# Last expert pair: gather, transposes and activation turn interleaved into the up products, finer final down-weight pieces, and the last output store split over two queues

A Trainium2 kernel in raw Bass, reviewed for correctness before it was run.

## The reference

~~~python
import math
import jax, jax.numpy as jnp
from jax import lax
import numpy as np
D_MODEL = 1024
BATCH = 1
SEQ = 256
DEPTH = 1
CONV_WIDTH = 512
CONV_K = 3
N_HEADS = 8
HEAD_DIM = 64
V_DIM = 2 * HEAD_DIM
ATTN_QK = N_HEADS * 2 * HEAD_DIM
ATTN_V = N_HEADS * V_DIM
Q_BLOCK = 128
N_BUCKETS = 32
MAX_DISTANCE = 128
N_EXPERTS = 32
TOP_K = 4
D_EXPERT = D_MODEL
SWIGLU_ALPHA = 1.702
SWIGLU_LIMIT = 7.0
MOE_BLOCK = 256
D_IN = 3 * CONV_WIDTH + 2 * ATTN_QK + ATTN_V + 2 * D_MODEL
EPS = 1e-6
kernel_name = "hybrid_conv_diffattn_moe_adaln_block"
def rmsnorm(x, g):
    xf = x.astype(jnp.float32)
    r = xf * lax.rsqrt(jnp.mean(xf * xf, axis=-1, keepdims=True) + EPS)
    return (r * g.astype(jnp.float32)).astype(x.dtype)
def t5_bucket(dist):
    max_exact = N_BUCKETS // 2
    d = jnp.maximum(dist, 1).astype(jnp.float32)
    large = max_exact + (jnp.log(d / max_exact) / math.log(MAX_DISTANCE / max_exact)
                         * (N_BUCKETS - max_exact)).astype(jnp.int32)
    large = jnp.minimum(large, N_BUCKETS - 1)
    return jnp.where(dist < max_exact, dist, large)
def causal_dwconv(u, w, b):
    S = u.shape[1]
    up = jnp.pad(u, ((0, 0), (CONV_K - 1, 0), (0, 0)))
    y = b
    for j in range(CONV_K):
        y = y + up[:, j:j + S] * w[j]
    return y
def diff_attention(q, k, v, lam, rel_table):
    B, S = q.shape[0], q.shape[1]
    nb = S // Q_BLOCK
    scale = HEAD_DIM ** -0.5
    k_pos = jnp.arange(S, dtype=jnp.int32)
    neg = jnp.finfo(jnp.float32).min
    qb = q.reshape(B, nb, Q_BLOCK, N_HEADS, 2, HEAD_DIM).transpose(1, 0, 2, 3, 4, 5)
    def block(args):
        q_blk, i = args
        q_pos = i * Q_BLOCK + jnp.arange(Q_BLOCK, dtype=jnp.int32)
        rel = q_pos[:, None] - k_pos[None, :]
        bias = rel_table[t5_bucket(jnp.maximum(rel, 0))]
        bias = bias.transpose(2, 0, 1).astype(jnp.float32)
        logits = jnp.einsum('bqhmd,bkhmd->bmhqk', q_blk, k,
                            preferred_element_type=jnp.float32) * scale + bias
        logits = jnp.where(rel >= 0, logits, neg)
        probs = jax.nn.softmax(logits, axis=-1)
        attn = probs[:, 0] - lam * probs[:, 1]
        return jnp.einsum('bhqk,bkhe->bqhe', attn.astype(v.dtype), v)
    out = lax.map(block, (qb, jnp.arange(nb, dtype=jnp.int32)))
    return out.transpose(1, 0, 2, 3, 4).reshape(B, S, N_HEADS, V_DIM)
def token_mixer(h, w_in, conv_w, conv_b, w_out_conv, lam, lam_init, subln_g, w_o_attn, rel_table, w_merge):
    B, S, _ = h.shape
    proj = jnp.einsum('bsd,de->bse', h, w_in)
    cuts = [CONV_WIDTH, 2 * CONV_WIDTH, 3 * CONV_WIDTH,
            3 * CONV_WIDTH + ATTN_QK, 3 * CONV_WIDTH + 2 * ATTN_QK,
            3 * CONV_WIDTH + 2 * ATTN_QK + ATTN_V,
            3 * CONV_WIDTH + 2 * ATTN_QK + ATTN_V + D_MODEL]
    cb, cc, cu, q, k, v, ga, gb = jnp.split(proj, cuts, axis=-1)
    y_a = jnp.einsum('bsc,cd->bsd', cb * causal_dwconv(cc * cu, conv_w, conv_b), w_out_conv)
    q = q.reshape(B, S, N_HEADS, 2, HEAD_DIM)
    k = k.reshape(B, S, N_HEADS, 2, HEAD_DIM)
    v = v.reshape(B, S, N_HEADS, V_DIM)
    o = diff_attention(q, k, v, lam, rel_table)
    o = rmsnorm(o, subln_g) * (1.0 - lam_init)
    y_b = jnp.einsum('bse,ed->bsd', o.reshape(B, S, ATTN_V), w_o_attn)
    merged = jax.nn.sigmoid(ga) * y_a + jax.nn.sigmoid(gb) * y_b
    return jnp.einsum('bsd,de->bse', merged, w_merge)
def moe(h, w_router, b_router, w_gate_up, b_gate_up, w_down, b_down):
    B, S, D = h.shape
    n = B * S
    hf = h.reshape(n, D)
    logits = jnp.dot(hf, w_router, preferred_element_type=jnp.float32) + b_router.astype(jnp.float32)
    top_logits, top_idx = lax.top_k(logits, TOP_K)
    top_w = jax.nn.softmax(top_logits, axis=-1)
    a = n * TOP_K
    flat_e = top_idx.reshape(a).astype(jnp.int32)
    flat_t = jnp.repeat(jnp.arange(n, dtype=jnp.int32), TOP_K)
    flat_w = top_w.reshape(a)
    order = jnp.argsort(flat_e)
    se, st, sw = flat_e[order], flat_t[order], flat_w[order]
    counts = jnp.bincount(flat_e, length=N_EXPERTS).astype(jnp.int32)
    padded = (counts + MOE_BLOCK - 1) // MOE_BLOCK * MOE_BLOCK
    start = jnp.cumsum(counts) - counts
    pend = jnp.cumsum(padded)
    pstart = pend - padded
    dest = pstart[se] + jnp.arange(a, dtype=jnp.int32) - start[se]
    n_blocks = -(-a // MOE_BLOCK) + N_EXPERTS
    rows = n_blocks * MOE_BLOCK
    row_tok = jnp.zeros((rows,), jnp.int32).at[dest].set(st)
    row_w = jnp.zeros((rows,), jnp.float32).at[dest].set(sw)
    block_e = jnp.minimum(jnp.searchsorted(pend, jnp.arange(n_blocks, dtype=jnp.int32) * MOE_BLOCK,
                                           side='right'), N_EXPERTS - 1).astype(jnp.int32)
    def expert_block(args):
        tok, wts, e = args
        xb = hf[tok]
        gu = jnp.dot(xb, w_gate_up[e]) + b_gate_up[e]
        glu = jnp.minimum(gu[:, ::2], SWIGLU_LIMIT)
        lin = jnp.clip(gu[:, 1::2], -SWIGLU_LIMIT, SWIGLU_LIMIT)
        act = glu * jax.nn.sigmoid(SWIGLU_ALPHA * glu) * (lin + 1.0)
        y = jnp.dot(act, w_down[e]) + b_down[e]
        return y.astype(jnp.float32) * wts[:, None]
    yb = lax.map(expert_block, (row_tok.reshape(n_blocks, MOE_BLOCK),
                                row_w.reshape(n_blocks, MOE_BLOCK), block_e))
    out = jnp.zeros((n, D), jnp.float32).at[row_tok].add(yb.reshape(rows, D))
    return out.astype(h.dtype).reshape(B, S, D)
def setup_inputs(seed: int = 0) -> dict:
    key = jax.random.key(seed)
    ks = jax.random.split(key, 32)
    f32 = jnp.float32
    L = DEPTH
    def nrm(k, shape, scale):
        return jax.random.normal(k, shape, f32) * scale
    return {
        'x': nrm(ks[0], (BATCH, SEQ, D_MODEL), 1.0),
        'c': nrm(ks[1], (BATCH, D_MODEL), 1.0),
        'w_ada': nrm(ks[2], (L, D_MODEL, 6 * D_MODEL), 0.5 * D_MODEL ** -0.5),
        'b_ada': nrm(ks[3], (L, 6 * D_MODEL), 0.02),
        'norm1_g': 1.0 + nrm(ks[4], (L, D_MODEL), 0.02),
        'norm2_g': 1.0 + nrm(ks[5], (L, D_MODEL), 0.02),
        'w_in': nrm(ks[6], (L, D_MODEL, D_IN), D_MODEL ** -0.5),
        'conv_w': nrm(ks[7], (L, CONV_K, CONV_WIDTH), CONV_K ** -0.5),
        'conv_b': nrm(ks[8], (L, CONV_WIDTH), 0.02),
        'w_out_conv': nrm(ks[9], (L, CONV_WIDTH, D_MODEL), CONV_WIDTH ** -0.5),
        'lambda_q1': nrm(ks[10], (L, HEAD_DIM), 0.1),
        'lambda_k1': nrm(ks[11], (L, HEAD_DIM), 0.1),
        'lambda_q2': nrm(ks[12], (L, HEAD_DIM), 0.1),
        'lambda_k2': nrm(ks[13], (L, HEAD_DIM), 0.1),
        'subln_g': 1.0 + nrm(ks[14], (L, V_DIM), 0.02),
        'w_o_attn': nrm(ks[15], (L, ATTN_V, D_MODEL), ATTN_V ** -0.5),
        'w_merge': nrm(ks[16], (L, D_MODEL, D_MODEL), D_MODEL ** -0.5),
        'w_router': nrm(ks[17], (L, D_MODEL, N_EXPERTS), D_MODEL ** -0.5),
        'b_router': nrm(ks[18], (L, N_EXPERTS), 0.01),
        'w_gate_up': nrm(ks[19], (L, N_EXPERTS, D_MODEL, 2 * D_EXPERT), D_MODEL ** -0.5),
        'b_gate_up': nrm(ks[20], (L, N_EXPERTS, 2 * D_EXPERT), 0.02),
        'w_down': nrm(ks[21], (L, N_EXPERTS, D_EXPERT, D_MODEL), D_EXPERT ** -0.5),
        'b_down': nrm(ks[22], (L, N_EXPERTS, D_MODEL), 0.02),
        'rel_bias_table': nrm(ks[23], (N_BUCKETS, N_HEADS), 0.5),
        'normf_g': 1.0 + nrm(ks[24], (D_MODEL,), 0.02),
    }
def reference(x, c, w_ada, b_ada, norm1_g, norm2_g, w_in, conv_w, conv_b, w_out_conv,
              lambda_q1, lambda_k1, lambda_q2, lambda_k2, subln_g, w_o_attn, w_merge,
              w_router, b_router, w_gate_up, b_gate_up, w_down, b_down, rel_bias_table, normf_g):
    for l in range(DEPTH):
        mod = jnp.dot(jax.nn.silu(c), w_ada[l]) + b_ada[l]
        sh1, sc1, g1, sh2, sc2, g2 = jnp.split(mod[:, None, :], 6, axis=-1)
        lam_init = 0.8 - 0.6 * math.exp(-0.3 * l)
        lam = (jnp.exp(jnp.sum(lambda_q1[l].astype(jnp.float32) * lambda_k1[l].astype(jnp.float32)))
               - jnp.exp(jnp.sum(lambda_q2[l].astype(jnp.float32) * lambda_k2[l].astype(jnp.float32)))
               + lam_init)
        h = rmsnorm(x, norm1_g[l]) * (1.0 + sc1) + sh1
        x = x + g1 * token_mixer(h, w_in[l], conv_w[l], conv_b[l], w_out_conv[l], lam, lam_init,
                                 subln_g[l], w_o_attn[l], rel_bias_table, w_merge[l])
        h = rmsnorm(x, norm2_g[l]) * (1.0 + sc2) + sh2
        x = x + g2 * moe(h, w_router[l], b_router[l], w_gate_up[l], b_gate_up[l], w_down[l], b_down[l])
    return rmsnorm(x, normf_g)
_drawn_inputs = setup_inputs
def setup_inputs(seed=0):
    import zlib
    import numpy as np
    out = dict(_drawn_inputs(seed))
    spreads = {}
    factors = {'norm1_g': 4.313,
     'norm2_g': 27.712,
     'conv_b': 57.152,
     'lambda_q1': 200.0,
     'lambda_q2': 200.0,
     'subln_g': 179.748,
     'b_router': 56.64,
     'b_gate_up': 64.0,
     'b_down': 200.0,
     'normf_g': 24.77,
     'lambda_k2': 6.813,
     'rel_bias_table': 7.046}
    for name, (base, spread) in spreads.items():
        noise = np.random.default_rng([zlib.crc32(name.encode()), seed]).standard_normal(out[name].shape)
        drawn = base * np.exp(spread * noise) if base else spread * noise
        out[name] = __import__('jax').numpy.asarray(drawn.astype(out[name].dtype))
    for name, factor in factors.items():
        out[name] = (out[name] * factor).astype(out[name].dtype)
    return out
~~~

## The kernel before

This version passed the check below.

Parts that the change does not touch are left out, as marked.

~~~python
import math
from contextlib import ExitStack
import numpy as np
import concourse.bass as bass
from concourse import mybir
F32 = mybir.dt.float32
F32R = mybir.dt.float32r
I32 = mybir.dt.int32
ALU = mybir.AluOpType
ACT = mybir.ActivationFunctionType
AX = mybir.AxisListType.X
P = 128
D = 1024
S = 256
KD = D // P
T = S // P
CONV = 512
KC = CONV // P
H = 8
HD = 64
VD = 2 * HD
NB = 32
MAX_DISTANCE = 128
E = 32
TOPK = 4
F = 1024
CAP = 64
LIMIT = 7.0
ALPHA = 1.702
EPS = 1e-6
LAM_INIT = 0.8 - 0.6 * math.exp(-0.3 * 0)
MASKED = -3.0e38
TAKEN = 3.0e38
SLOT = 2048
NSLOT = 6
UP_SLOTS = 4
TWICE = 4
ROUNDS = -(-S // CAP)
CATCH_UP = 8
LAST_PIECES = [((0, 4), (4, 6), (6, 8)), ((0, 2), (2, 4), (4, 6), (6, 7), (7, 8))]
V_G1, V_CB, V_CW, V_SUB, V_C = 0, 8, 12, 24, 25
NVEC = 33
K_OF = [slice(0, 2), slice(2, 4), slice(4, 8)]
FOURS = [slice(k, 4 * P, 4) for k in range(4)]
M_SH1, M_SC1, M_SH2, M_SC2 = 0, 8, 24, 32
C_ID, C_TRI, C_ONE, C_IOTA, C_THR, C_PAIR, C_FOUR, C_QUAD = 0, 128, 256, 384, 448, 452, 454, 455
NCONST = 455 + 32
NSMALL = 1300
Q0, K0, V0, Q1, K1, V1, CB, CC, CU, GA0, GA1, GB0, GB1, OC0, OC1, WO0, WO1, MG0, MG1 = range(19)
PANEL_COL = {CB: 0, CC: 512, CU: 1024, Q0: 1536, Q1: 2048, K0: 2560, K1: 3072, V0: 3584, V1: 4096,
             GA0: 4608, GA1: 5120, GB0: 5632, GB1: 6144}
CHUNKS = [(p, j) for j in range(2) for p in (Q0, K0, V0)]
CHUNKS += [(p, j) for p in range(Q1, 19) for j in range(1 if p in (OC0, OC1) else 2)]
CHUNK_NO = {pj: n for n, pj in enumerate(CHUNKS)}
LAST_CHUNK = {p: CHUNK_NO[(p, 0 if p in (OC0, OC1) else 1)] for p in range(19)}
ADA_AT = {7 + k: ("ada", 1, k) for k in range(KD)}
ADA_AT.update({3 + k if k < 4 else 10 + 2 * k: ("ada", 2, k) for k in range(KD)})
ADA_ADDED = {2 + k if k < 4 else 8 + 2 * k: k for k in range(KD)}
ADA_SUMMED = 23
STREAM = []
# ... lines 61 to 64 left out
STAGE, WIDE, WIDE_UNTIL = 3, 5, 16
BUFFER, BEFORE, USES = {}, {}, {}
# ... lines 67 to 69 left out
for _n in range(len(STREAM)):
    _wide = _wide and not (STREAM[_n][0] == "w" and STREAM[_n][1] > WIDE_UNTIL)
    _b = min(range(WIDE if _wide else STAGE), key=lambda b: _last.get(b, -1))
    if STREAM[_n][0] == "ada" and not _wide:
        _b = WIDE - 1
    BEFORE[_n] = _last.get(_b)
    _last[_b] = _n
    _uses[_b] += 1
    BUFFER[_n], USES[_n] = _b, _uses[_b]
BIAS_AFTER = 2
STAGE_ORDER = sorted(range(STAGE), key=lambda b: _last[b])
STAGE_LAST = [STREAM[_last[b]][1] for b in STAGE_ORDER]
AFTER = {7: [("att", 0)], 8: [("att", 1)], 9: [("att", 2)], 10: [("att", 3)], 11: [("att", 4)], 12: [("att", 5)],
         13: [("att", 6)], 14: [("att", 7)], 15: [("att", 8)], 16: [("att", 9)], 17: [("att", 10)],
         20: [("modt", 0)], 25: [("modt", 1)], 26: [("modt", 2)], 27: [("modt", 3)]}
LATE_LOADS = 24
CONV_TAPS, CONV_HI, CONV_LO, ROUTER_WEIGHTS, ROUTER_BIAS, BDOWN_SCALED = (17, 19, 21), 23, 24, 26, 28, 29
EARLY = {11: 2, 28: 0, 33: 1}
REST = [6, 3, 4, 5, 7, 8, 9]
# ... lines 89 to 105 left out
def block_kernel(nc, x, c, w_ada, b_ada, norm1_g, norm2_g, w_in, conv_w, conv_b, w_out_conv,
# ... lines 107 to 109 left out
    with ExitStack() as ctx:
        base = [(nc.sbuf_base + 31) // 32 * 32]
        def region(cols):
            cols = -(-cols // 8) * 8
            base[0] += 4 * cols
            return base[0] - 4 * cols
        def at(name, offset, cols, dt=F32):
            return nc.alloc_sbuf_tensor_at(name, [P, cols], dt, offset=offset)
        def sb(name, cols):
            return at(name, region(cols), cols)
        def sem(name):
            return ctx.enter_context(nc.semaphore(name))
        x_sb = sb("x_sb", T * D)[:, :].rearrange("p (t n) -> p t n", t=T)
        o_xn = region(2048)
        r_xn = at("r_xn", o_xn, 2048)
# ... lines 125 to 255 left out
        ps = ctx.enter_context(nc.psum_tensor("ps", [P, 8, 512], F32))
        scratch = nc.dram_tensor("bias_rows", (H, 384), F32, kind="Internal").ap()
# ... lines 258 to 309 left out
        def slot(j, parity):
            return NSLOT + j if j < TWICE and parity else j
        def wait_up(eng, j, m, parity, last):
            if last:
                eng.wait_ge(last_landed[TWICE * parity + j], 16)
# ... lines 315 to 356 left out
        def _(sp):
            def load_slot(j, e, parity, last=False):
                n = slot(j, parity)
                if j >= TWICE:
# ... lines 361 to 377 left out
            for t in range(T):
                sp.dma_start(x_sb[:, t, :], x_dram[t]).then_inc(x_landed, 16)
            sp.dma_start(cst[:, :], consts).then_inc(rows_landed, 16)
            def ada_quarter(q):
# ... lines 382 to 411 left out
            for n, what in enumerate(STREAM):
# ... lines 413 to 418 left out
                buf, landed, _ = front_chunk(n)
                if BEFORE[n] is not None:
                    wait_front_used(sp, STREAM[BEFORE[n]])
                if what[0] == "ada":
# ... lines 423 to 429 left out
                sp.dma_start(dst, front_source(what, 1)).then_inc(landed, 16)
                early = EARLY.get(what[1]) if what[0] == "w" else None
                if early == 2:
                    sp.wait_ge(x_turned, 1)
# ... lines 434 to 438 left out
                elif early == 1:
                    wait_product(sp, OC1, 1)
                    wait_evacuated(sp, OC1, 1)
                    sp.wait_ge(gates_ready, 2)
                if early is not None:
                    load_slot(early, 0, 0)
            for n in REST:
# ... lines 446 to 459 left out
            sp.wait_ge(routed, 1)
            final = sp.value_load(last_pair[0:1, 0:1], min_val=E // 2 - 1, max_val=ROUNDS * E // 2 - 1)
            ahead_of_final = sp.value_load(last_pair[0:1, 1:2], min_val=E // 2 - 2, max_val=ROUNDS * E // 2 - 2)
            def rest_of_next(i, parity):
                for j in range(TWICE, NSLOT):
# ... lines 465 to 468 left out
                    load_slot(j, (i + 1) % E, 1 - parity)
            def first_of_second(i, parity, last=False):
                some_of_second(i, parity, 0, TWICE, last)
            def blocks_of_second(i, parity):
                for b in range(2):
                    sp.wait_ge(up_used, UP_SLOTS * i + 2 * b + 2)
                    load_block(b, (i + 2) % E, parity)
            def some_of_second(i, parity, first, end, last=False):
                for j in range(first, end):
                    sp.wait_ge(up_used, UP_SLOTS * i + (j + 1))
                    load_slot(j, (i + 2) % E, parity, last)
            for p in range(2):
                first_of_second(p, p)
# ... lines 482 to 495 left out
            def last_down(p):
                for n, (first, end) in enumerate(LAST_PIECES[p]):
                    j = first // 4
                    if p == 0:
                        sp.wait_ge(down_used, 4 * ahead_of_final + 2 + j + 1)
                    else:
                        sp.wait_ge(up_used, 2 * UP_SLOTS * final + j + 1)
                    cols = slice(D * (first - 4 * j), D * (end - 4 * j))
                    rows_of = w_down[0, (2 * final + p) % E, 4 * P * j:4 * P * j + 4 * P, :]
                    src = rows_of.rearrange("(p k) n -> p (k n)", k=4)[:, cols]
                    dst = expert[UP_SLOTS + j if p == 0 else j]
                    sp.dma_start(dst[:, cols], src).then_inc(piece_landed[p][n], 16)
            rest_of_next(2 * ahead_of_final, 0)
            for p in range(2):
                first_of_second(2 * ahead_of_final + p, p, True)
            for p in range(2):
                last_down(p)
            for half in range(2):
                cols = slice(512 * half, 512 * half + 512)
                sp.wait_ge(y0_out, half + 1)
                sp.dma_start(out_dram[0, :, cols], x_sb[:, 0, cols]).then_inc(stored, 16)
            for half in range(2):
                cols = slice(512 * half, 512 * half + 512)
                sp.wait_ge(y1_out, half + 1)
                sp.dma_start(out_dram[1, :, cols], x_sb[:, 1, cols]).then_inc(stored, 16)
            sp.wait_ge(stored, 16 * 2 * T)
        @block.gpsimd
        def _(pool):
            own = Steps(pool, pool_step)
            def root(dst, src, n, t=0):
                w = slice(t, t + src.shape[1])
                own.done(nc.gpsimd.tensor_scalar(padded[:, w], src, 1.0 / n, EPS, ALU.mult, ALU.add))
                own.wait()
                return nc.gpsimd.tensor_tensor(dst, padded[:, w], minus_half[:, w], ALU.pow)
            def root_of_halves(t):
                own.done(nc.gpsimd.tensor_tensor(stat[:, 4 + t:5 + t], stat[:, 4 + t:5 + t], stat[:, 6 + t:7 + t],
                                                 ALU.add))
                own.wait()
                return root(stat[:, 2 + t:3 + t], stat[:, 4 + t:5 + t], D, t)
            nc.gpsimd.memset(r_work[:, 0:1024], 0.0).then_inc(bada_cleared, 1)
            nc.gpsimd.memset(r_bada[:, 512:2048], 0.0).then_inc(bada_cleared, 1)
            own.done(nc.gpsimd.memset(minus_half, -0.5))
            pool.wait_ge(sumsq, 2)
# ... lines 539 to 559 left out
        def _(pe):
# ... lines 561 to 592 left out
            def ada_quarter_chunk(q, c):
                if c == 0 and q == 0:
                    pe.wait_ge(c_ready, 1)
                elif c == 0:
# ... lines 597 to 633 left out
            keep_warm(1)
            def product_pass(n, step):
                if step == 0:
                    pe.wait_ge(h_hi_ready, (1, 2, 2, 4)[n])
                    pe.wait_ge(hi_ready, n + 1)
                    if n < 2:
                        pe.wait_ge(xT_act, 2)
                        pe.wait_ge(xT_dve, 2)
                elif step == 1:
                    pe.wait_ge(h_lo_ready, min(n, 2) + 1)
                else:
                    pe.wait_ge(lo_ready, n + 1)
                w_part = (w_hi, w_hi, w_lo)[step][n % 2]
                x_part = (x_hi, x_lo, x_hi)[step]
                for q in range(2):
                    for blk in range(2 if n == 3 else 4):
                        for k in range(4 if n == 3 else 2):
# ... lines 651 to 656 left out
                            m = pe.matmul(ps[:, bank, side * S:side * S + S], w_slice, x_slice,
                                          start=(n == 0 and step == 0 and side == 0 and k == 0),
                                          stop=(n == 3 and step == 2 and side == 1 and k == 3),
                                          skip_group_check=True)
# ... lines 661 to 710 left out
            def attention(n):
# ... lines 712 to 733 left out
                if 2 <= n <= H + 1:
# ... lines 735 to 742 left out
                    pe.matmul(ps[:, 5, P:S], pT[:, P:S], v_sb[:, 0, cols], start=True, stop=False)
                    pe.matmul(ps[:, 5, P:S], pT[:, S:S + P], v_sb[:, 1, cols], start=False,
                              stop=True).then_inc(pv_done, 1)
                if 3 <= n <= H + 2:
# ... lines 747 to 770 left out
            def turn_x1(half, t):
                pe.wait_ge(x1_ready, 2 * half + t + 1)
                for k in range(4):
                    mm = pe.transpose(ps[:, 2 + 2 * t + half, k * P:k * P + P],
                                      x_sb[:, t, 512 * half:512 * half + 512][:, FOURS[k]], ident)
                mm.then_inc(x1_turned, 1)
            def route(half, t):
                if half and t:
                    pe.wait_ge(x1T_dve, 1)
                else:
# ... lines 781 to 786 left out
            for n in range(len(CHUNKS)):
                if n in ADA_AT and ADA_AT[n][1] == 1:
                    ada_chunk(*ADA_AT[n][1:])
                if n == 2:
# ... lines 791 to 803 left out
                elif n in (1, 3):
                    for step in range(3):
                        product_pass(n, step)
                else:
                    product(n)
                if n == ADA_SUMMED:
                    ada_sum()
                for kind, step in AFTER.get(n, []):
                    if kind == "att":
                        attention(step)
                    else:
                        mod_step(step)
                if n == ROUTER_BIAS:
                    pe.wait_ge(wra_ready, 1)
# ... lines 818 to 825 left out
            def start_sum(t, half):
                pe.matmul(ps[:, 4 + 2 * t + half, :], ident, x_sb[:, t, 512 * half:512 * half + 512],
                          start=True, stop=False, skip_group_check=True)
            start_sum(0, 0)
# ... lines 830 to 833 left out
            def gate_up_bias(i, parity):
                pe.wait_ge(gu_free, i + 1)
                pe.wait_ge(sel_ready, i + 1)
                for g in range(2):
                    for j in range(2):
                        rows_of = slice(64 * g + 32 * j, 64 * g + 32 * j + 32)
                        pe.matmul(ps[CAP * g:CAP * g + CAP, j, :], sel[parity][rows_of], bgu[rows_of, :],
                                  start=True, stop=False)
# ... lines 842 to 849 left out
            pe.matmul(ps[:, 3, 0:E], ones, mask[:, 1, :], start=False, stop=True).then_inc(pos_done, 1)
            def gather():
                for t in range(T):
                    for half in range(2):
                        mm = pe.matmul(ps[CAP * half:CAP * half + CAP, 2, :], g_hot[:, t, :],
                                       x_sb[:, t, 512 * half:512 * half + 512], start=(t == 0), stop=(t == T - 1))
                mm.then_inc(gathered, 1)
            def turn_gathered(i):
                pe.wait_ge(gathered_read, i + 1)
                for q in range(4):
                    mm = pe.transpose(ps[:, 2, q * P:q * P + P], g_rows[:, FOURS[q]], ident)
                mm.then_inc(gather_done, 1)
            start_sum(1, 0)
            pe.wait_ge(hot_ready, 1)
            gather()
            start_sum(1, 1)
            turn_gathered(0)
            pe.wait_ge(wp_ready, 1)
            pe.wait_ge(routed, 1)
            for t in range(T):
                mm = pe.transpose(ps[:, 3, S + t * P:S + t * P + P], wp[:, t, :], ident)
            mm.then_inc(wp_turned, 1)
            def scatter(weights, end):
                for t in range(T):
                    for half in range(2):
                        rows_of = slice(CAP * half, CAP * half + CAP)
                        mm = pe.matmul(ps[:, 4 + 2 * t + half, :], weights[rows_of, t * P:t * P + P], y2[rows_of, :],
                                       start=False, stop=end, skip_group_check=True)
                        if end:
                            mm.then_inc(last_scatter, 1)
            final = pe.value_load(last_pair[0:1, 0:1], min_val=E // 2 - 1, max_val=ROUNDS * E // 2 - 1)
            def up_product(i, p, m, last):
                pe.wait_ge(xg_ready, 2 * i + 1)
                for k in range(KD):
                    if k == 2:
                        pe.wait_ge(xg_ready, 2 * i + 2)
                        pe.wait_ge(wp_ready, i + 2)
                        for t in range(T):
                            mm = pe.transpose(ps[:, 2, t * P:t * P + P], wp[:, t, :], ident)
                        mm.then_inc(wp_turned, 1)
                    if k % 2 == 0:
                        wait_up(pe, k // 2, m, p, last)
                    buf = expert[slot(k // 2, p)]
                    for j in range(2):
                        for g in range(2):
                            col = 2048 * (k % 2) + 1024 * g + 512 * j
                            mm = pe.matmul(ps[CAP * g:CAP * g + CAP, j, :], xg[:, 2 * (k % 4) + k // 4, :],
                                           buf[:, col:col + 512], start=False, stop=(k == KD - 1))
                    if k % 2 == 1:
                        mm.then_inc(up_used, 1)
            def down_rows(turned, bank, q, buf):
                g, ch = q // 4, q % 4
                for half in range(2):
                    col = 1024 * ch + 512 * half
                    mm = pe.matmul(ps[CAP * half:CAP * half + CAP, bank, :], turned[:, ch, CAP * g:CAP * g + CAP],
                                   buf[:, col:col + 512], start=(q == 0), stop=(q == F // P - 1))
                if ch == 3:
                    mm.then_inc(down_used, 1)
            def turn_act(i, bank):
                pe.wait_ge(act_ready, i + 1)
                for q in range(4):
                    mm = pe.transpose(ps[:, bank, q * P:q * P + P], act_sb[:, q * P:q * P + P], ident)
                mm.then_inc(act_turned, 1)
            def next_tokens(i):
                pe.wait_ge(hot_ready, i + 1)
                pe.wait_ge(st_ready, i + 1)
                gather()
            def pair(m):
                for p in range(2):
                    i = 2 * m + p
                    up_product(i, p, m, False)
                    pe.wait_ge(st_ready, i + 1)
                    pe.wait_ge(y_ready, i + 1)
                    scatter(st[1 - p], False)
                    next_tokens(i + 1)
                    turn_act(i, 3)
                    turn_gathered(i + 1)
                    pe.wait_ge(aT_ready, i + 1)
                    for q in range(F // P):
                        if q % 4 == 0:
                            wait_down(pe, UP_SLOTS + q // 4, i)
                        down_rows(aT, 3, q, expert[UP_SLOTS + q // 4])
                    gate_up_bias(i + 1, 1 - p)
            def last_down_pieces(p, first_piece, end_piece):
                turned, bank = ((aT, 3), (aT_last, 0))[p]
                for n in range(first_piece, end_piece):
                    pe.wait_ge(piece_landed[p][n], 16)
                    for q in range(*LAST_PIECES[p][n]):
                        down_rows(turned, bank, q, expert[(UP_SLOTS if p == 0 else 0) + q // 4])
            with pe.Fori(0, final) as m:
                pair(m)
            up_product(2 * final, 0, final, True)
            pe.wait_ge(st_ready, 2 * final + 1)
            pe.wait_ge(y_ready, 2 * final + 1)
            scatter(st[1], False)
            next_tokens(2 * final + 1)
            turn_act(2 * final, 3)
            turn_gathered(2 * final + 1)
            gate_up_bias(2 * final + 1, 1)
            up_product(2 * final + 1, 1, final, True)
            pe.wait_ge(aT_ready, 2 * final + 1)
            last_down_pieces(0, 0, 1)
            pe.wait_ge(st_ready, 2 * final + 3)
            turn_act(2 * final + 1, 2)
            last_down_pieces(0, 1, len(LAST_PIECES[0]))
            pe.wait_ge(aT_ready, 2 * final + 2)
            last_down_pieces(1, 0, 1)
            pe.wait_ge(y_ready, 2 * final + 2)
            scatter(st[0], False)
            last_down_pieces(1, 1, len(LAST_PIECES[1]))
            pe.wait_ge(last_rows, 1)
            scatter(st[1], True)
        @block.scalar
        def _(act):
            own = Steps(act, act_step)
            act.dma_start(rows[V_C:V_C + KD, :], c[0].rearrange("(k n) -> k n", n=P)).then_inc(rows_landed, 16)
            act.dma_start(rows[V_G1:V_G1 + KD, :], norm1_g[0].rearrange("(k n) -> k n", n=P)).then_inc(rows_landed, 16)
            act.dma_start(rows[V_CB:V_CB + KC, :], conv_b[0].rearrange("(k n) -> k n", n=P)).then_inc(rows_landed, 16)
# ... lines 968 to 970 left out
            for t in range(T):
                act.wait_ge(x_landed, 16 * T)
                act.activation(xn[:, t, :], x_sb[:, t, :], ACT.Square, accum_out=stat[:, t:t + 1]).then_inc(sumsq, 1)
            act.wait_ge(vec_ready, 1)
            act.activation(csig, vecT[:, V_C:V_C + KD], ACT.Sigmoid).then_inc(csig_ready, 1)
# ... lines 976 to 1049 left out
            for n, (p, j) in enumerate(CHUNKS):
# ... lines 1051 to 1071 left out
                if n == BIAS_AFTER:
                    act.wait_ge(bias_out, 16)
                    act.wait_ge(ada_used, 5)
                    act.dma_start(bias_t, dap(scratch, 0, [[1, P], [384, H], [1, S]])).then_inc(bias_back, 16)
                for kind, step in AFTER.get(n, []):
                    if kind == "att":
                        attention(step)
                if n == CONV_HI:
                    act.wait_ge(conv_ready, 1)
                    act.wait_ge(scores_done, H)
                    act.activation(b_hi, bT, ACT.Copy).then_inc(conv_hi, 1)
                if n == LATE_LOADS:
# ... lines 1084 to 1088 left out
                    for half in range(2):
                        act.dma_start(y2[CAP * half:CAP * half + E, :],
                                      b_down[0, :, 512 * half:512 * half + 512]).then_inc(late_landed, 16)
                if p in (WO0, WO1) and n == LAST_CHUNK[p]:
                    for q in (2 * (p == WO1), 2 * (p == WO1) + 1):
                        act.wait_ge(m_ready, q + 1)
# ... lines 1095 to 1097 left out
            for half in range(2):
                for t in range(T):
                    act.wait_ge(x1_ready, 2 * half + t + 1)
                    if half or t:
                        act.wait_ge(x1_sumsq, 2 * half + t)
                    act.activation(junk2, x_sb[:, t, 512 * half:512 * half + 512], ACT.Square,
                                   accum_out=stat[:, 4 + 2 * half + t:5 + 2 * half + t]).then_inc(x1_sumsq, 1)
                    if not (half and t):
                        act.wait_ge(x1_turned, 2 * half + t + 1)
                        act.activation(x1T[:, 4 * half:4 * half + 4, t * P:t * P + P],
                                       ps[:, 2 + 2 * t + half, :].rearrange("p (k n) -> p k n", k=4),
                                       ACT.Copy).then_inc(x1T_ready, 1)
            for t in range(T):
                act.wait_ge(lg_ready, 1)
                act.activation(ex[:, t, :], lg[t][:, 0:E], ACT.Exp, bias=ntop[:, t:t + 1]).then_inc(ex_ready, 1)
            def read_gathered(i):
                act.wait_ge(gathered, i + 1)
                act.activation(g_rows, ps[:, 2, :], ACT.Copy).then_inc(gathered_read, 1)
            read_gathered(0)
            act.dma_start(nfb, dap(normf_g, 0, [[0, P], [1, D]])).then_inc(nf_landed, 16)
            act.wait_ge(routed, 1)
            final = act.value_load(last_pair[0:1, 0:1], min_val=E // 2 - 1, max_val=ROUNDS * E // 2 - 1)
            def pair(m, last):
                for p in range(2):
                    i = 2 * m + p
                    act.wait_ge(glu_ready, i + 1)
                    act.activation(sig, glu, ACT.Sigmoid, scale=ALPHA).then_inc(sig_ready, 1)
                    if not (last and p == 1):
                        read_gathered(i + 1)
                    act.wait_ge(act_turned, i + 1)
                    dst, bank = (aT_last, 2) if last and p == 1 else (aT, 3)
                    act.activation(dst, ps[:, bank, :].rearrange("p (c n) -> p c n", c=4),
                                   ACT.Copy).then_inc(aT_ready, 1)
            with act.Fori(0, final) as m:
                pair(m, False)
            pair(final, True)
            for t in range(T):
                act.wait_ge(last_scatter, 2 * t + 2)
                if t:
                    act.wait_ge(fin_sumsq, t)
                act.activation(r_cu[:, 0:D], ps[:, 4 + 2 * t:6 + 2 * t, :].rearrange("p b n -> p (b n)"), ACT.Square,
                               accum_out=stat[:, 4 + t:5 + t]).then_inc(fin_sumsq, 1)
            act.wait_ge(fin_gain, 1)
            act.wait_ge(r_fin_made, 1)
            for half in range(2):
                cols = slice(512 * half, 512 * half + 512)
                act.activation(x_sb[:, 0, cols], x_sb[:, 0, cols], ACT.Copy, scale=stat[:, 2:3]).then_inc(y0_out, 1)
        @block.vector
        def _(v):
            own = Steps(v, dve_step)
            def normalise(dst, src, r):
                return v.tensor_scalar(dst, src, r, None, ALU.mult)
            v.wait_ge(vec_turned, 1)
            v.tensor_copy(vecT, ps[:, 7, 0:NVEC]).then_inc(vec_ready, 1)
            v.wait_ge(csig_ready, 1)
            own.done(v.tensor_tensor(csig, csig, vecT[:, V_C:V_C + KD], ALU.mult))
            own.wait()
            v.tensor_copy(cs32, csig.unsqueeze(2).broadcast_to([P, KD, 32])).then_inc(c_ready, 1)
            v.wait_ge(r_x_ready, 1)
            for t in range(T):
                normalise(xn[:, t, :], x_sb[:, t, :], stat[:, 2 + t:3 + t]).then_inc(xn_ready, 1)
            v.wait_ge(lam_landed, 64)
            lam = lam_rows.rearrange("p (a b) n -> p a b n", b=2)
            own.done(v.tensor_tensor(lam[:, :, 0, :], lam[:, :, 0, :], lam[:, :, 1, :], ALU.mult))
            own.wait()
            v.tensor_reduce(lam_s[:, 0:2], lam[:, :, 0, :], AX, ALU.add).then_inc(lam_exp, 1)
# ... lines 1164 to 1226 left out
            def split(n):
                v.wait_ge(hi_ready, n + 1)
                src = front_chunk(STREAM.index(("w", n)))[0][:, :].rearrange("p (k n) -> p k n", k=4)
                v.tensor_tensor(w_lo[n % 2], src, w_hi[n % 2], ALU.subtract).then_inc(lo_ready, 1)
            def attention(n, between):
                if n < H:
                    v.wait_ge(scores_done, n + 1)
# ... lines 1234 to 1243 left out
                    v.tensor_reduce(neg_max[:, 2:4], logit[:, :, P:P + S], AX, ALU.max,
                                    negate=True).then_inc(scores_read, 1)
                between()
                if 3 <= n <= H + 2:
                    h = n - 3
# ... lines 1249 to 1253 left out
                if n < H:
# ... lines 1255 to 1258 left out
                    own.wait()
                    segs = (slice(0, P), slice(P, P + S))
                    for b in range(2):
                        own.done(v.tensor_scalar(logit[:, 1, segs[b]], logit[:, 1, segs[b]],
# ... lines 1263 to 1339 left out
            def residual(half, t):
# ... lines 1341 to 1343 left out
                wait_product(v, p, t)
                v.tensor_tensor(tmp, ps[:, t, :], g1b[:, cols], ALU.mult).then_inc(bank_free[t], 1)
                wait_evacuated(v, p, t)
                v.tensor_tensor(x_sb[:, t, cols], x_sb[:, t, cols], tmp, ALU.add).then_inc(x1_ready, 1)
            for b in range(2):
                mod_rows(b)
# ... lines 1350 to 1353 left out
            for n, (p, j) in enumerate(CHUNKS):
# ... lines 1355 to 1382 left out
                if n == CONV_LO:
                    v.wait_ge(conv_hi, 1)
                    v.tensor_tensor(b_lo, bT, b_hi, ALU.subtract).then_inc(conv_lo, 1)
                if ends and p in (WO0, WO1):
                    for q in (2 * (p == WO1), 2 * (p == WO1) + 1):
                        merged_lo(q)
                for kind, step in steps:
                    if kind == "att":
                        attention(step, split_next)
                    else:
                        mod_step(step)
                if n in CONV_TAPS:
                    conv_tap(CONV_TAPS.index(n))
# ... lines 1396 to 1411 left out
            def select(e, parity):
                src = quad[:, bass.ds(e, 1)] if not isinstance(e, int) else quad[:, e:e + 1]
                v.tensor_copy(sel[parity], src.broadcast_to([P, CAP])).then_inc(sel_ready, 1)
            select(0, 0)
# ... lines 1416 to 1450 left out
            def gather_hot(e):
                for t in range(T):
                    ins = v.tensor_scalar(g_hot[:, t, :], iota, posm[:, t, bass.ds(e, 1)] if not isinstance(e, int)
                                          else posm[:, t, e:e + 1], stat[:, 2 + t:3 + t], ALU.is_equal, ALU.mult)
                ins.then_inc(hot_ready, 1)
            def tokens_in():
                def per_chunk(cols, qs):
                    return cols.rearrange("p (h q) -> p q h", h=2)[:, qs, :].unsqueeze(3).broadcast_to([P, 2, 2, CAP])
                dst = xg.rearrange("p (q h) n -> p q h n", h=2)
                src = ps[:, 2, :].rearrange("p (q h n) -> p q h n", q=4, h=2)
                for qs in (slice(0, 2), slice(2, 4)):
                    own.done(v.tensor_tensor(dst[:, qs], src[:, qs], per_chunk(a2, qs), ALU.mult))
                    own.wait()
# ... lines 1464 to 1483 left out
            v.tensor_copy(scrap[:, 2:3], ones[:, 0:1]).then_inc(routed, 1)
            v.wait_ge(gather_done, 1)
            tokens_in()
            v.wait_ge(wp_turned, 1)
            v.tensor_copy(st[1], ps[:, 3, S:2 * S]).then_inc(st_ready, 1)
            own.wait()
            final = v.value_load(last_pair[0:1, 0:1], min_val=E // 2 - 1, max_val=ROUNDS * E // 2 - 1)
            def ready(m, p, last):
                i = 2 * m + p
                e, e_next = (2 * m + p) % E, (2 * m + p + 1) % E
                if not (last and p == 1):
                    v.wait_ge(gather_done, i + 1)
                    gather_hot(e_next)
                    select(e_next, 1 - p)
# ... lines 1498 to 1501 left out
                                          comb[:, t, bass.ds(e, 1)], ALU.is_equal, ALU.mult)
                ins.then_inc(wp_ready, 1)
                v.wait_ge(wp_ready, i + 2)
                own.done(v.tensor_scalar(posm[:, :, bass.ds(e, 1)], posm[:, :, bass.ds(e, 1)], float(-CAP), None,
                                         ALU.add))
            ready(0, 0, False)
            before, per_pair = own.n, 2 * 4
            def pair(m, last):
                for p in range(2):
                    i = 2 * m + p
                    v.wait_ge(wp_turned, i + 2)
                    v.tensor_copy(st[p], ps[:, 2, 0:S]).then_inc(st_ready, 1)
                    v.wait_ge(up_used, UP_SLOTS * (i + 1))
                    gu = ps[:, 0:2, :].rearrange("p b (n two) -> p b n two", two=2)
                    v.tensor_scalar(glu.rearrange("p (b n) -> p b n", b=2), gu[:, :, :, 0], LIMIT, None,
                                    ALU.min).then_inc(glu_ready, 1)
                    v.tensor_scalar(lin.rearrange("p (b n) -> p b n", b=2), gu[:, :, :, 1], LIMIT, -LIMIT,
                                    ALU.min, ALU.max).then_inc(gu_free, 1)
                    v.wait_ge(glu_ready, i + 1)
                    v.wait_ge(gu_free, i + 2)
                    own.done(v.scalar_tensor_tensor(out=lin, in0=lin, scalar=1.0, in1=glu, op0=ALU.add, op1=ALU.mult))
                    own.wait()
                    v.wait_ge(sig_ready, i + 1)
                    v.tensor_tensor(act_sb.rearrange("p (c n) -> p n c", c=4),
                                    lin.rearrange("p (n c) -> p n c", c=4),
                                    sig.rearrange("p (n c) -> p n c", c=4), ALU.mult).then_inc(act_ready, 1)
                    if not (last and p == 1):
                        v.wait_ge(gather_done, i + 2)
                        tokens_in()
                        ready(m + 1 if p else m, 1 - p, last)
                    if last and p == 0:
                        continue
                    if last:
                        v.wait_ge(down_used, 2 * i)
                        v.tensor_tensor(y2, ps[:, 3, :], g2h, ALU.mult).then_inc(y_ready, 1)
                        v.wait_ge(down_used, 2 * i + 2)
                        v.tensor_tensor(y2, ps[:, 0, :], g2h, ALU.mult).then_inc(last_rows, 1)
                    else:
                        v.wait_ge(down_used, 2 * i + 2)
                        v.tensor_tensor(y2, ps[:, 3, :], g2h, ALU.mult).then_inc(y_ready, 1)
            with v.Fori(0, final) as m:
                own.n, own.base = before, per_pair * m
                pair(m, False)
                assert own.n == before + per_pair, own.n - before
            own.n, own.base = before, per_pair * final
            pair(final, True)
            def final_gain(t):
                v.wait_ge(fin_sumsq, t + 1)
                v.tensor_tensor(x_sb[:, t, :], ps[:, 4 + 2 * t:6 + 2 * t, :].rearrange("p b n -> p (b n)"), nfb,
                                ALU.mult).then_inc(fin_gain, 1)
            v.wait_ge(nf_landed, 16)
# ... lines 1553 to 1556 left out
            for half in range(2):
                cols = slice(512 * half, 512 * half + 512)
                v.tensor_scalar(x_sb[:, 1, cols], x_sb[:, 1, cols], stat[:, 3:4], None, ALU.mult).then_inc(y1_out, 1)
def distance_bucket(dist):
    exact = NB // 2
# ... lines 1562 to 1579 left out
_INS = ["x", "c", "w_ada", "b_ada", "norm1_g", "norm2_g", "w_in", "conv_w", "conv_b", "w_out_conv",
        "lambda_q1", "lambda_k1", "lambda_q2", "lambda_k2", "subln_g", "w_o_attn", "w_merge",
        "w_router", "b_router", "w_gate_up", "b_gate_up", "w_down", "b_down", "rel_bias_table", "normf_g"]
def kernel(**inputs):
# ... lines 1584 to 1589 left out
    for name, a in given.items():
        arrays[f"in_{name}"] = a
        args.append(nc.dram_tensor(f"in_{name}", a.shape, mybir.dt.from_np(a.dtype), kind="ExternalInput").ap())
    args.append(nc.dram_tensor("out_0", (1, S, D), F32, kind="ExternalOutput").ap())
# ... lines 1594 to 1597 left out
~~~

## The change

The change shortens the tail after the expert loop. In the last pair, the token gather and its transpose for the final expert run inside the up product of the expert before it. The first expert's activation transpose runs inside the second's up product, so the tensor engine need not stall on the scalar and vector engines. The last down-weight load for the first expert of the pair is cut into smaller pieces so its products can start sooner. The second half of the last output rows is stored from the scalar queue while the sync queue stores the first half.

~~~diff
--- before.py
+++ after.py
@@ -36,9 +36,9 @@
 UP_SLOTS = 4
 TWICE = 4
 ROUNDS = -(-S // CAP)
 CATCH_UP = 8
-LAST_PIECES = [((0, 4), (4, 6), (6, 8)), ((0, 2), (2, 4), (4, 6), (6, 7), (7, 8))]
+LAST_PIECES = [((0, 4), (4, 6), (6, 7), (7, 8)), ((0, 2), (2, 4), (4, 6), (6, 7), (7, 8))]
 V_G1, V_CB, V_CW, V_SUB, V_C = 0, 8, 12, 24, 25
 NVEC = 33
 K_OF = [slice(0, 2), slice(2, 4), slice(4, 8)]
 FOURS = [slice(k, 4 * P, 4) for k in range(4)]
@@ -513,12 +513,10 @@
             for half in range(2):
                 cols = slice(512 * half, 512 * half + 512)
                 sp.wait_ge(y0_out, half + 1)
                 sp.dma_start(out_dram[0, :, cols], x_sb[:, 0, cols]).then_inc(stored, 16)
-            for half in range(2):
-                cols = slice(512 * half, 512 * half + 512)
-                sp.wait_ge(y1_out, half + 1)
-                sp.dma_start(out_dram[1, :, cols], x_sb[:, 1, cols]).then_inc(stored, 16)
+            sp.wait_ge(y1_out, 1)
+            sp.dma_start(out_dram[1, :, 0:512], x_sb[:, 1, 0:512]).then_inc(stored, 16)
             sp.wait_ge(stored, 16 * 2 * T)
         @block.gpsimd
         def _(pool):
             own = Steps(pool, pool_step)
@@ -877,17 +875,19 @@
                                        start=False, stop=end, skip_group_check=True)
                         if end:
                             mm.then_inc(last_scatter, 1)
             final = pe.value_load(last_pair[0:1, 0:1], min_val=E // 2 - 1, max_val=ROUNDS * E // 2 - 1)
-            def up_product(i, p, m, last):
+            def up_product(i, p, m, last, between={}):
                 pe.wait_ge(xg_ready, 2 * i + 1)
                 for k in range(KD):
                     if k == 2:
                         pe.wait_ge(xg_ready, 2 * i + 2)
                         pe.wait_ge(wp_ready, i + 2)
                         for t in range(T):
                             mm = pe.transpose(ps[:, 2, t * P:t * P + P], wp[:, t, :], ident)
                         mm.then_inc(wp_turned, 1)
+                    for step in between.get(k, []):
+                        step()
                     if k % 2 == 0:
                         wait_up(pe, k // 2, m, p, last)
                     buf = expert[slot(k // 2, p)]
                     for j in range(2):
@@ -937,17 +937,21 @@
                     for q in range(*LAST_PIECES[p][n]):
                         down_rows(turned, bank, q, expert[(UP_SLOTS if p == 0 else 0) + q // 4])
             with pe.Fori(0, final) as m:
                 pair(m)
-            up_product(2 * final, 0, final, True)
-            pe.wait_ge(st_ready, 2 * final + 1)
+            def gather_last():
+                pe.wait_ge(hot_ready, 2 * final + 2)
+                pe.wait_ge(st_ready, 2 * final + 1)
+                gather()
+            def turn_gathered_last():
+                turn_gathered(2 * final + 1)
+            def turn_act_of_first():
+                turn_act(2 * final, 3)
+            up_product(2 * final, 0, final, True, {4: [gather_last], 6: [turn_gathered_last]})
             pe.wait_ge(y_ready, 2 * final + 1)
             scatter(st[1], False)
-            next_tokens(2 * final + 1)
-            turn_act(2 * final, 3)
-            turn_gathered(2 * final + 1)
             gate_up_bias(2 * final + 1, 1)
-            up_product(2 * final + 1, 1, final, True)
+            up_product(2 * final + 1, 1, final, True, {4: [turn_act_of_first]})
             pe.wait_ge(aT_ready, 2 * final + 1)
             last_down_pieces(0, 0, 1)
             pe.wait_ge(st_ready, 2 * final + 3)
             turn_act(2 * final + 1, 2)
@@ -1119,11 +1123,13 @@
             final = act.value_load(last_pair[0:1, 0:1], min_val=E // 2 - 1, max_val=ROUNDS * E // 2 - 1)
             def pair(m, last):
                 for p in range(2):
                     i = 2 * m + p
+                    if last and p == 0:
+                        read_gathered(i + 1)
                     act.wait_ge(glu_ready, i + 1)
                     act.activation(sig, glu, ACT.Sigmoid, scale=ALPHA).then_inc(sig_ready, 1)
-                    if not (last and p == 1):
+                    if not last:
                         read_gathered(i + 1)
                     act.wait_ge(act_turned, i + 1)
                     dst, bank = (aT_last, 2) if last and p == 1 else (aT, 3)
                     act.activation(dst, ps[:, bank, :].rearrange("p (c n) -> p c n", c=4),
@@ -1141,8 +1147,10 @@
             act.wait_ge(r_fin_made, 1)
             for half in range(2):
                 cols = slice(512 * half, 512 * half + 512)
                 act.activation(x_sb[:, 0, cols], x_sb[:, 0, cols], ACT.Copy, scale=stat[:, 2:3]).then_inc(y0_out, 1)
+            act.wait_ge(y1_out, 2)
+            act.dma_start(out_dram[1, :, 512:1024], x_sb[:, 1, 512:1024]).then_inc(stored, 16)
         @block.vector
         def _(v):
             own = Steps(v, dve_step)
             def normalise(dst, src, r):
@@ -1516,21 +1524,25 @@
                     v.tensor_scalar(glu.rearrange("p (b n) -> p b n", b=2), gu[:, :, :, 0], LIMIT, None,
                                     ALU.min).then_inc(glu_ready, 1)
                     v.tensor_scalar(lin.rearrange("p (b n) -> p b n", b=2), gu[:, :, :, 1], LIMIT, -LIMIT,
                                     ALU.min, ALU.max).then_inc(gu_free, 1)
+                    if last and p == 0:
+                        v.wait_ge(gather_done, i + 2)
+                        tokens_in()
                     v.wait_ge(glu_ready, i + 1)
                     v.wait_ge(gu_free, i + 2)
                     own.done(v.scalar_tensor_tensor(out=lin, in0=lin, scalar=1.0, in1=glu, op0=ALU.add, op1=ALU.mult))
                     own.wait()
                     v.wait_ge(sig_ready, i + 1)
                     v.tensor_tensor(act_sb.rearrange("p (c n) -> p n c", c=4),
                                     lin.rearrange("p (n c) -> p n c", c=4),
                                     sig.rearrange("p (n c) -> p n c", c=4), ALU.mult).then_inc(act_ready, 1)
-                    if not (last and p == 1):
+                    if not last:
                         v.wait_ge(gather_done, i + 2)
                         tokens_in()
                         ready(m + 1 if p else m, 1 - p, last)
                     if last and p == 0:
+                        ready(m, 1, last)
                         continue
                     if last:
                         v.wait_ge(down_used, 2 * i)
                         v.tensor_tensor(y2, ps[:, 3, :], g2h, ALU.mult).then_inc(y_ready, 1)
~~~

## The check

The check is the build for the chip, then a run in the instruction-level simulator with its race detector on. The run must end, and the outputs must be finite and agree with the reference within bounds. The ways it can end:

A. it passes
B. a data race: two accesses to the same memory (SBUF, PSUM or DRAM) that nothing orders, a PSUM bank conflict among them
C. a semaphore race: a wait that different increments can meet, or an increment or clear that is not ordered with a wait and can change what the wait sees
D. deadlock or hang: instructions wait on each other for ever, whether the build finds the cycle, the simulator stops, or the run times out
E. NaN or inf turns up in an output or on the way
F. wrong values: finite, but they differ from the reference by more than the check allows
G. a read of memory that was never written or still holds another tile's data, or an access out of bounds
H. the build refuses the kernel: no space, an operand or instruction that the hardware rules do not allow, or a check of the builder such as low-precision accumulation
I. the chip stops the program with an error

## The review, before the run

**PSUM bank 2 in the last pair (least trust).** Write f for `final` and i = 2f. Bank 2 is used in turn by these accesses, among others:
- the `wp` transposes at `k == 2`;
- the vector copy `v.tensor_copy(st[p], ps[:, 2, 0:S])`;
- the gather;
- the transposed gather.

The gather must follow the vector copy.

Count `st_ready`. The copy of `st[1]` before the loop makes it 1, and the copy in trip i makes it i+2. The copy at i = 2f therefore brings it to 2f+2.

The old path called `next_tokens(2 * final + 1)`, whose `pe.wait_ge(st_ready, i + 1)` is a wait for 2f+2. The new `gather_last` has `pe.wait_ge(st_ready, 2 * final + 1)`. The copy of trip 2f-1 already meets that. It is the count the scatter of `st[1]` needs, not the one that frees bank 2.

Could another wait supply the order?
- `hot_ready` 2f+2 comes from `gather_hot` inside `ready` for trip 2f, which the vector engine runs before this copy. The initial `gather_hot` gives 1 and `ready(0, 0)` gives 2.
- `wp_ready` 2f+2 and `xg_ready` 4f+2 also come before the copy.
- `wait_up(..., last)` waits on `last_landed`. The visible code issues those loads behind `up_used` counts of trips 2f-2 and 2f-1.

No visible wait on the tensor engine between the `wp` transposes and the gather at `k == 4` follows the vector read. Only the eight matmuls of k = 2 and 3 separate them, which is time and not order. The gather writes all 512 columns of bank 2 on both partition halves, so it overlaps the 256 columns being read. If the copy were late, `st[0]` would hold gathered tokens. On the chip, the Trainium skill's PSUM page says two engines in one bank and quadrant at once raise a collision. A happens-before detector should report the pair. In likely timing the copy finishes first, so values alone might look right.

**Gather to `xg`, otherwise.** The scalar engine's `read_gathered(2f+1)` waits `gathered` 2f+2. `turn_gathered` waits `gathered_read` 2f+2, and the vector engine waits `gather_done` 2f+2. `tokens_in` overwrites `xg` after `up_used` 4(2f+1), so every reader has finished. Safe.

**Deadlock.** The scalar engine now takes the gather before `glu_ready`, and `gather_last` has no wait on that engine. `act_ready` 2f+1 needs `sig_ready`, which needs `glu_ready` and, since the scalar engine now takes the gather first, `gathered` 2f+2. `turn_act_of_first` at `k == 4` comes after `xg_ready` 4f+4 and `wp_ready` 2f+3, which the vector engine supplies without needing `act_turned`. No cycle.

**Bank 3 and `act_sb`.** `y_ready` 2f+1 is awaited before `turn_act(2f, 3)`, so the previous down result has been read. The next write of `act_sb` follows `up_used` 4(2f+2), issued after the transpose. Safe.

**Banks 0 and 1.** `gate_up_bias(2f+1, 1)` still waits `gu_free` 2f+2. Safe.

**Scatter.** It needs `st_ready` 2f+1, already met in `gather_last`, and `y_ready` 2f+1, which is still there. Safe.

**Step counts.** `own` steps are reordered only in the unrolled last pair and keep program order. The assertion covers the loop alone.

**Pieces.** (6,7) and (7,8) both give j = 1 and columns 2D:3D and 3D:4D, and the consumer walks the same list. The `piece_landed` allocation is not shown; if it follows `LAST_PIECES`, it fits.

**Stores.** Four DMAs of 16 reach `16 * 2 * T` = 64. The scalar queue waits `y1_out` 2 and the sync queue waits 1. Safe.

**Numerics and shapes.** Nothing new beyond order.

Chances: A 9%, B 83%, C 2%, D 2%, E 0.5%, F 1.5%, G 1%, H 1%, I 0%.
Forecast: B.

## The result

The version failed with a data race.

~~~text
PsumBankConflict: PSUM bank conflict (core 0): DVE READ(ps) and the earlier PE WRITE(ps) both use PSUM bank 2, partitions 0-31, and nothing orders them: the earlier instruction is PE instruction #3923 and engine DVE is only synchronized with PE instructions through #3914. Two engines may not access one 2048-byte PSUM bank within the same 32-partition quadrant at the same time, reads included and whether or not their bytes overlap (here partitions 0-63 on PE and 0-127 on DVE): the bank is one single-ported RAM per partition and the hardware does not arbitrate. On trn2 the NEFF runs to completion and NRT reports TRAINIUM_NC_ERROR_TYPE_PSUM_COLLISION (NRT_EXEC_COMPLETED_WITH_ERR, code 1004), a colliding read can return corrupted data and a colliding Activation or DVE write is mostly dropped; measured for every pairing of a PE write, an Activation read or write and a DVE read or write in one block, clean across quadrants and across banks. Order the two with a semaphore wait, or put them on different banks. (neuron-cc's scheduler fences such pairs, in a pass concourse does not run; Tile serializes the accesses to each PSUM bank.)
Prior Instruction I-3138 :  PE Matmult wait:S[st_ready]>=R[PE_tmp_3135] out=[dt.float32@ps_set+1024:[[4096, 64], [1, 512]]] in=[dt.float32@x_sb_49_set:[[2048, 128], [1, 512]], dt.float32@r_work_56_set+2048:[[2756, 128], [1, 64]]] start_tensor_calc=True stop_tensor_calc=False tile_size=(128, 64) tile_position=(0, 0) 
Current Instruction I-4483 : DVE TensorCopy wait:S[wp_turned]>=R[DVE_tmp_4480] out=[dt.float32@r_work_56_set+1536:[[2756, 128], [1, 256]]] in=[dt.float32@ps_set+1024:[[4096, 128], [1, 256]]]  update:S[st_ready]++1
~~~

## The repair

A later version passed the same check. Against the failing version:

~~~diff
--- before.py
+++ after.py
@@ -934,19 +934,19 @@
                 turned, bank = ((aT, 3), (aT_last, 0))[p]
                 for n in range(first_piece, end_piece):
                     pe.wait_ge(piece_landed[p][n], 16)
                     for q in range(*LAST_PIECES[p][n]):
                         down_rows(turned, bank, q, expert[(UP_SLOTS if p == 0 else 0) + q // 4])
             with pe.Fori(0, final) as m:
                 pair(m)
             def gather_last():
                 pe.wait_ge(hot_ready, 2 * final + 2)
-                pe.wait_ge(st_ready, 2 * final + 1)
+                pe.wait_ge(st_ready, 2 * final + 2)
                 gather()
             def turn_gathered_last():
                 turn_gathered(2 * final + 1)
             def turn_act_of_first():
                 turn_act(2 * final, 3)
             up_product(2 * final, 0, final, True, {4: [gather_last], 6: [turn_gathered_last]})
             pe.wait_ge(y_ready, 2 * final + 1)
             scatter(st[1], False)
             gate_up_bias(2 * final + 1, 1)
~~~

## Why

The fault is one count in the new helper. `gather_last` runs in trip i = 2f of the unrolled last pair, where f is `final`, and holds `pe.wait_ge(st_ready, 2 * final + 1)`.

Count `st_ready`. The copy `v.tensor_copy(st[1], ps[:, 3, S:2 * S])` before the loop makes it 1. In each trip i, `v.tensor_copy(st[p], ps[:, 2, 0:S])` raises it to i + 2. So 2f+1 is reached by trip 2f-1 (f is at least 15 by the `min_val` of its load), and it takes a count of 2f+2 to say that trip 2f's copy has finished reading bank 2.

Between the last pair's two up products, the version before had two tensor-engine waits on this semaphore. One was `pe.wait_ge(st_ready, 2 * final + 1)` before `scatter(st[1], False)`. The other was inside `next_tokens(2 * final + 1)`, where `pe.wait_ge(st_ready, i + 1)` comes to 2f+2. The change dropped the call, and with it the larger count, and moved the smaller one in front of the gather.

The events in trip 2f are as follows. At `k == 2` the tensor engine transposes `wp` into bank 2 and increments `wp_turned`. It then issues the matmuls of k = 2 and k = 3, four each. At `k == 4` it runs `gather_last`. `hot_ready` 2f+2 comes from `gather_hot` in `ready` for trip 2f, which the vector engine runs before the copy, so it does not order the two. The gather writes bank 2 while the copy may still have to read it.

The message fits. The prior instruction is a matmul that waits on `st_ready`, writes `ps_set+1024` (bank 2 at 512 columns a bank) and covers 64 partitions by 512 columns with start set. That is the gather's first matmul. The current one is the copy that waits on `wp_turned` and increments `st_ready`. The detector knows the vector engine to be synchronized through PE #3914. If that is the second `wp` transpose, the eight matmuls are #3915 to #3922 and the gather's first is #3923, as reported. This assumes that waits and register operations are not numbered. The loop's own gather cannot be the one, since its wait is unchanged and the earlier version passed with it.

The repair changes one line, to `pe.wait_ge(st_ready, 2 * final + 2)`. The matmul now starts only after the copy of trip 2f has completed. That is a true order between read and write, so it cures the fault and does not merely quiet the checker. The larger count also covers the need of `scatter(st[1], False)`. It makes no cycle: the copy needs `wp_turned` 2f+2, which the tensor engine gives at `k == 2`, before it waits.

The finer `LAST_PIECES`, the split store, the moved `read_gathered` and `tokens_in`, and `turn_act_of_first` have nothing to do with it. The repaired version keeps them all and passes.

The evidence does not settle whether the copied values were wrong in the failing version. The run is reported only for the conflict, and no comparison of outputs is shown for it.

## On a chip

It can fail on a chip, by the Trainium skill's PSUM page: a tensor-engine write and a vector-engine read of one bank and quadrant at once are not arbitrated, the run ends with status 1004, and the read mostly returns wrong data. The code adds a second harm: a gather that lands before the copy replaces the 256 columns that `st[0]` should receive, even with no overlap in time. How often either would happen on a chip is not run.

## The review in hindsight

The review was right, and the deciding step was the count: "The copy at i = 2f therefore brings it to 2f+2." It set that against the 2f+1 in `gather_last`, recovered 2f+2 from the removed `next_tokens(2 * final + 1)`, and then checked that `hot_ready`, `wp_ready` and `xg_ready` all come before the copy.

One sentence was weaker: "In likely timing the copy finishes first, so values alone might look right." Nothing was worked out to support it. The report names the PE write as the earlier of the two accesses, which gives no support to the guess, though it does not show the times. The forecast did not rest on that sentence.

## What to carry to other kernels

When work is hoisted into an earlier place and a helper call is replaced by hand-written waits, evaluate both the old and the new wait as counts for that trip and compare them. A semaphore that serves two purposes, such as "this operand is ready" and "this bank has been read", can need a different count for each. For a reused PSUM bank, find the wait that follows the last read, because matmuls in between give time and not order.
